# A change to a kernel

A Trainium2 kernel in Tile. Each change is traced through the code before it is run; then its result is given, and at the end why.

## The inputs

From the reference program:

~~~python
D_MODEL = 1024
BATCH = 1
SEQ = 512
DEPTH = 2
GRID_W = 64
CTX_LEN = 256
N_MIXERS = 2
N_SSD_LAYERS = (DEPTH + N_MIXERS - 1) // N_MIXERS
N_GM_LAYERS = DEPTH // N_MIXERS
N_MOD = 9
MACARON_W = 0.5
EPS = 1e-6
FFN_DIM = 2816
SSD_INNER = 2 * D_MODEL
SSD_HEAD_DIM = 64
SSD_HEADS = SSD_INNER // SSD_HEAD_DIM
SSD_GROUPS = 8
SSD_HPG = SSD_HEADS // SSD_GROUPS
SSD_STATE = 128
SSD_CONV = 5
SSD_CHUNK = 128
SSD_CONV_DIM = SSD_INNER + 2 * SSD_GROUPS * SSD_STATE
SSD_PROJ = SSD_INNER + SSD_CONV_DIM + 2 * SSD_HEADS
GM_CHUNK = 128
GM_INNER = 2 * D_MODEL
GM_GROUPS = 8
GM_GROUP_DIM = GM_INNER // GM_GROUPS
kernel_name = 'hybrid_ssd_gmlp_macaron_dit_block'
_first_inputs = setup_inputs
_narrow_inputs = setup_inputs
~~~

The reference program's inputs, by name, type and shape:

~~~text
x: float32 [1, 512, 1024]
c: float32 [1, 1024]
ctx: float32 [1, 256, 1024]
c_ctx: float32 [1024]
ada_w: float32 [2, 1024, 9216]
ada_b: float32 [2, 9216]
norm_g: float32 [2, 6, 1024]
ffn_w_in: float32 [2, 2, 1024, 5632]
ffn_w_out: float32 [2, 2, 2816, 1024]
ssd_w_in: float32 [1, 1024, 6208]
ssd_conv_w: float32 [1, 5, 4096]
ssd_conv_b: float32 [1, 4096]
ssd_dt_bias: float32 [1, 2, 32]
ssd_A_log: float32 [1, 2, 32]
ssd_D: float32 [1, 32]
ssd_norm_g: float32 [1, 2048]
ssd_w_out: float32 [1, 2048, 1024]
gm_w_in: float32 [1, 1024, 4096]
gm_v_g: float32 [1, 2048]
gm_v_b: float32 [1, 2048]
gm_w_s: float32 [1, 8, 128, 128]
gm_b_s: float32 [1, 8, 128]
gm_w_out: float32 [1, 2048, 1024]
~~~

## The kernel

This version passes the check below.

~~~python
import math
from contextlib import ExitStack, contextmanager
from itertools import chain, cycle, repeat
import concourse.bass as bass
import concourse.tile as tile
from concourse import mybir
F32 = mybir.dt.float32
F32R = mybir.dt.float32r
AF = mybir.ActivationFunctionType
ALU = mybir.AluOpType
PSUM = bass.MemoryType.PSUM
DRAM = bass.MemoryType.DRAM
D = 1024
SEQ = 512
CTX = 256
KC = 8
NT = 4
NTC = 2
FF = 2816
NFP = FF // 128
EPS = 1e-6
NG = 8
def f32(ap):
    return ap.bitcast(F32)
def build(tc, I, out, upto=99):
    nc = tc.nc
    es = ExitStack()
    V, S, G, T, Q = nc.vector, nc.scalar, nc.gpsimd, nc.tensor, nc.sync
    def pool(name, bufs=1, space=None, stack=None, side="left"):
        kw = {"side": side} if space is None else {"space": space}
        if space is not DRAM:
            kw["reuse_waits"] = "tile"
        return (stack or es).enter_context(tc.tile_pool(name=name, bufs=bufs, **kw))
    const = pool("const")
    up = pool("up")
    rawp = pool("rawp")
    wp = pool("wp")
    smp = pool("smp")
    psp = pool("psp", 8, PSUM)
    drp = pool("drp", 1, DRAM)
    cnt = [0]
    def nm(s):
        cnt[0] += 1
        return f"{s}_{cnt[0]}"
    def ps_tile(tag="ps", bufs=4):
        return psp.tile([128, 512], F32, tag=tag, name=nm("ps"), bufs=bufs)
    chp = pool("chp")
    def ja(shape=(128, 1024)):
        return chp.tile(list(shape), F32, tag="ja", name=nm("ja"), bufs=3)
    def ub(shape=(128, 1024)):
        return chp.tile(list(shape), F32, tag="ub", name=nm("ub"), bufs=2)
    def sm(n=1):
        return smp.tile([128, n], F32, tag=f"sm{n}", name=nm("sm"), bufs=12)
    NW = 8
    ring = [None]
    def extra_w(p, n, first=()):
        ring[0] = chain(first, cycle([(wp, "w", NW)] * NW + [(p, "w2", n)] * n))
    def w_tile(shape=(128, 1024)):
        p, tag, n = next(ring[0])
        return p.tile(list(shape), F32R, tag=tag, name=nm("w"), bufs=n)
    raws = [None]
    def extra_raw(p, n):
        raws[0] = cycle([(rawp, "raw", 3)] * 3 + [(p, "raw2", n)] * n)
    extra_raw(None, 0)
    def raw_tile(shape=(128, 1024)):
        p, tag, n = next(raws[0])
        return p.tile(list(shape), F32, tag=tag, name=nm("raw"), bufs=n)
    def split(src, h, l, eng=None):
        S.copy(out=h, in_=src)
        (eng or V).tensor_tensor(out=l, in0=src, in1=f32(h), op=ALU.subtract)
    def load_w(dram, shape=(128, 1024), eng=None):
        r = raw_tile(shape)
        Q.dma_start(out=r, in_=dram)
        h, l = w_tile(shape), w_tile(shape)
        split(r, h, l, eng)
        return h, l
    def mm(o, a, b, start, stop):
        T.matmul(o, a, b, start=start, stop=stop)
    sc = const.tile([128, D], F32, name="sc")
    Q.dma_start(out=sc, in_=I["c"].to_broadcast([128, D]))
    S.activation(sc, sc, AF.Silu)
    ident = const.tile([128, 128], F32, name="ident")
    S.dma_start(out=ident, in_=I["consts"][:, :128])
    cols = const.tile([128, 240], F32, name="cols")
    S.dma_start(out=cols, in_=I["cols"])
    ada_b = cols[:, 0:144].rearrange("p (l f) -> p l f", l=2)
    norm_g = cols[:, 144:240].rearrange("p (l s k) -> p l s k", l=2, s=6)
    neghalf = const.tile([128, 2], F32, name="neghalf")
    V.memset(neghalf[:, 0:1], -0.5)
    V.memset(neghalf[:, 1:2], EPS * D)
    nhalf, epsd = neghalf[:, 0:1], neghalf[:, 1:2]
    def load_x(src, stack):
        xp = pool(nm("xp"), stack=stack, side="right")
        ts = [xp.tile([128, D], F32, tag=f"x{t}", name=nm("x")) for t in range(NT)]
        for t in range(NT):
            Q.dma_start(out=ts[t], in_=src[t])
        return ts
    mods = const.tile([128, 2, 72], F32, name="mods")
    modc = const.tile([128, 40], F32, name="modc")
    pre = const.tile([128, 2, 3, 2, 8], F32, name="pre")
    prec = const.tile([128, 2, 2, 8], F32, name="prec")
    gates = const.tile([128, 8], F32, name="gates")
    gcol = const.tile([128, 8], F32, name="gcol")
    uh = up.tile([128, KC, SEQ], F32R, name="uh")
    ul = up.tile([128, KC, SEQ], F32R, name="ul")
    scc_box = [None]
    def ada_tile(l, f):
        r = raw_tile()
        Q.dma_start(out=r, in_=I["ada"][l, f])
        scc = scc_box[0]
        if l == 0 and f < 40 and scc is not None:
            j = ja()
            V.tensor_tensor_reduce(out=j, in0=r, in1=scc, op0=ALU.mult, op1=ALU.add, scale=1.0,
                                   scalar=0.0, accum_out=modc[:, f:f + 1])
        V.tensor_tensor_reduce(out=r, in0=r, in1=sc, op0=ALU.mult, op1=ALU.add, scale=1.0,
                               scalar=0.0, accum_out=mods[:, l, f:f + 1])
        if f % 8 == 7:
            m = f // 8
            fin_mod(l, m, mods[:, l], pre[:, l, m // 3])
            if l == 0 and f < 40 and scc is not None:
                fin_mod(l, m, modc, prec[:, m // 3])
    def fin_mod(l, m, md, dst):
        a = md[:, m * 8:m * 8 + 8]
        s = m // 3
        b = ada_b[:, l, m * 8:m * 8 + 8]
        if m % 3 == 0:
            V.tensor_tensor(out=dst[:, 1, :], in0=a, in1=b, op=ALU.add)
        elif m % 3 == 1:
            V.scalar_tensor_tensor(out=a, in0=a, scalar=1.0, in1=b, op0=ALU.add, op1=ALU.add)
            V.tensor_tensor(out=dst[:, 0, :], in0=a, in1=norm_g[:, l, 2 * s, :], op=ALU.mult)
        else:
            V.tensor_tensor(out=a, in0=a, in1=b, op=ALU.add)
    bgq = [(0, f) for f in range(16, 72)] + [(1, f) for f in range(72)]
    bgpos = [0]
    def bg(n):
        for _ in range(n):
            if bgpos[0] < len(bgq):
                ada_tile(*bgq[bgpos[0]])
                bgpos[0] += 1
    def bg_until(l, m):
        while bgpos[0] + 16 < l * 72 + m * 8 + 8:
            bg(1)
    def gg_row(l, s, md, weight):
        m = 3 * s + 2
        gsb = smp.tile([128, 8], F32, tag="gsb", name=nm("gsb"), bufs=2)
        V.scalar_tensor_tensor(out=gsb, in0=md[:, m * 8:m * 8 + 8], scalar=weight * 32.0,
                               in1=norm_g[:, l, 2 * s + 1, :], op0=ALU.mult, op1=ALU.mult)
        pt = ps_tile()
        T.transpose(out=pt[:8, :128], in_=gsb, identity=ident)
        g8 = smp.tile([8, 128], F32, tag="g8", name=nm("g8"), bufs=2)
        V.tensor_copy(g8, pt[:8, :128])
        d = drp.tile([1, D], F32, name=nm("ggd"))
        Q.dma_start(out=d.rearrange("o (a b) -> (o a) b", a=8), in_=g8)
        row = chp.tile([128, D], F32, tag="row", name=nm("row"), bufs=1)
        Q.dma_start(out=row, in_=d.to_broadcast([128, D]))
        return row
    def post_norm(ps2, x, row, y_extra=None):
        junk = ja()
        ss = sm(2)
        for h in range(2):
            S.activation(junk[:, h * 512:(h + 1) * 512], ps2[h], AF.Square, accum_out=ss[:, h:h + 1])
        v = sm(2)
        G.tensor_tensor(out=v[:, 0:1], in0=ss[:, 0:1], in1=epsd, op=ALU.add)
        G.tensor_tensor(out=v[:, 1:2], in0=v[:, 0:1], in1=ss[:, 1:2], op=ALU.add)
        r = sm()
        G.tensor_tensor(out=r, in0=v[:, 1:2], in1=nhalf, op=ALU.pow)
        for h in range(2):
            hs = slice(h * 512, (h + 1) * 512)
            V.scalar_tensor_tensor(out=junk[:, hs], in0=ps2[h], scalar=r, in1=row[:, hs],
                                   op0=ALU.mult, op1=ALU.mult)
        V.tensor_tensor(out=x, in0=x, in1=junk, op=ALU.add)
        return junk
    def pre_norm(x, ab, dh, dl, t, xr=None):
        xr = ja() if xr is None else xr
        ss, v, r = sm(), sm(), sm()
        S.activation(xr, x, AF.Square, accum_out=ss)
        G.tensor_tensor(out=v, in0=ss, in1=epsd, op=ALU.add)
        G.tensor_tensor(out=r, in0=v, in1=nhalf, op=ALU.pow)
        V.tensor_scalar(xr, x, r, 32.0, op0=ALU.mult, op1=ALU.mult)
        return lambda: to_features(xr, ab, dh, dl, t)
    def to_features(xr, ab, dh, dl, t):
        u = ub((128, KC, 128))
        for q in range(2):
            pt = ps_tile("pb" if q else "ps")
            for k in range(4):
                kk = q * 4 + k
                T.transpose(out=pt[:, k * 128:(k + 1) * 128], in_=xr[:, kk * 128:(kk + 1) * 128], identity=ident)
            for k in range(4):
                kk = q * 4 + k
                pk = pt[:, k * 128:(k + 1) * 128]
                if k % 2:
                    V.tensor_scalar(u[:, kk, :], pk, ab[:, 0, kk:kk + 1], ab[:, 1, kk:kk + 1],
                                    op0=ALU.mult, op1=ALU.add)
                else:
                    S.activation(u[:, kk, :], pk, AF.Identity, scale=ab[:, 0, kk:kk + 1], bias=ab[:, 1, kk:kk + 1])
        ts = slice(t * 128, (t + 1) * 128)
        a = S.copy(out=dh[:, :, ts], in_=u)
        b = V.tensor_tensor(out=dl[:, :, ts], in0=u, in1=f32(dh[:, :, ts]), op=ALU.subtract)
        lasts[:] = [a.ins, b.ins]
    lasts = []
    @contextmanager
    def behind(on):
        with ExitStack() as st:
            for i in lasts if on else ():
                st.enter_context(tc.issue_after(i))
            yield
    def fm_mm(ps, w, uhh, ull, lo, hi):
        wh, wl = w
        wh3, wl3 = (z.rearrange("p (k m) -> p k m", k=KC) for z in (wh, wl))
        for k in range(KC):
            mm(ps, wh3[:, k], uhh[:, k, lo:hi], k == 0, False)
            mm(ps, wh3[:, k], ull[:, k, lo:hi], False, False)
            mm(ps, wl3[:, k], uhh[:, k, lo:hi], False, k == KC - 1)
    posts = []
    def out_gen(src, nch, wdram, toks, post, tail=4, bgn=0, spilled=False, banks=None, inter=None, now=99, slots=None):
        nt = len(toks)
        ps = [[ps_tile(banks or ("pb" if h else "ps")) for h in range(2)] for _ in toks]
        t0, ntok = toks[0] * 128, nt * 128
        def prep_h(cp):
            hh, hl = w_tile((128, 2, ntok)), w_tile((128, 2, ntok))
            if spilled and cp not in spilled:
                hs = raw_tile((128, 2, ntok))
                Q.dma_start(out=hs, in_=src[cp][:, :, t0:t0 + ntok])
            else:
                hs = src[cp][:, :, t0:t0 + ntok]
            split(hs, hh, hl)
            return hh, hl
        def mms(c, w, hx, t):
            (wh, wl), (hh, hl) = w, hx
            i = c % 2
            ts = slice(t * 128, (t + 1) * 128)
            first, last = c == 0, c == nch - 1
            for h in range(2):
                hs = slice(h * 512, (h + 1) * 512)
                mm(ps[t][h], hh[:, i, ts], wh[:, hs], first, False)
                mm(ps[t][h], hh[:, i, ts], wl[:, hs], False, False)
                mm(ps[t][h], hl[:, i, ts], wh[:, hs], False, last)
        held, pend = [], []
        for cp in range(nch // 2):
            if slots and 2 * cp == nch - tail:
                ring[0] = chain(slots, ring[0])
            hx = prep_h(cp)
            for i in range(2):
                c = 2 * cp + i
                w = load_w(wdram[c])
                if c >= nch - tail:
                    held.append((c, w, hx))
                    continue
                for t in range(nt):
                    mms(c, w, hx, t)
                if inter and c % 3 == 2:
                    inter.pop(0)()
                yield
            if 2 * cp < nch - tail:
                bg(bgn)
        for t in range(nt):
            for a in held:
                mms(*a, t)
            if now:
                pend.append(post(toks[t], ps[t]))
                if 0 < t <= now and pend[0]:
                    pend.pop(0)()
            else:
                posts.append(lambda t=t: pend.append(post(toks[t], ps[t])))
                posts.append(lambda: pend.pop(0)())
        if now:
            posts.extend(z for z in pend if z)
    def out_phase(*a, **k):
        for _ in out_gen(*a, **k):
            pass
    def ffn_in(wdram, uhh, ull, ntok, fpool, bgn, nhalf_pairs=2, inter=None, start=None):
        hts = []
        box = [None]
        half = ntok // 2
        def fin(f, pg, pu):
            nb = 1024 // ntok
            if f % nb == 0:
                box[0] = fpool.tile([128, nb, ntok], F32, tag="hT", name=nm("hT"), bufs=11)
            if f % 2 == 0:
                hts.append(box[0][:, f % nb:f % nb + 2, :])
            sil = fpool.tile([128, ntok], F32, tag="sil", name=nm("sil"), bufs=2)
            S.activation(sil, pg[:, :ntok], AF.Silu)
            V.tensor_tensor(out=hts[-1][:, f % 2, :], in0=pu[:, :ntok], in1=sil, op=ALU.mult)
        first = []
        if start:
            nhalf_pairs = len(start)
            for f, (pg, pu) in enumerate(start):
                fin(f, pg, pu)
        for f in range(0 if start else nhalf_pairs):
            first.append((load_w(wdram[2 * f]), load_w(wdram[2 * f + 1]), ps_tile(), ps_tile("pb")))
            for j in range(2):
                fm_mm(first[f][2 + j][:, :half], first[f][j], uhh, ull, 0, half)
                if posts and f + j:
                    posts.pop(0)()
        while posts and not inter:
            posts.pop(0)()
        for f in range(len(first)):
            for j in range(2):
                fm_mm(first[f][2 + j][:, half:ntok], first[f][j], uhh, ull, half, ntok)
            fin(f, *first[f][2:])
        for f in range(nhalf_pairs, NFP):
            with behind(first and f < nhalf_pairs + 2):
                pp = []
                for j in range(2):
                    w = load_w(wdram[2 * f + j])
                    p = ps_tile("pb" if j else "ps")
                    fm_mm(p[:, :ntok], w, uhh, ull, 0, ntok)
                    pp.append(p)
                fin(f, *pp)
                bg(bgn)
            if inter:
                inter.pop(0)()
        return hts
    ucstk = ExitStack()
    ucp = pool("ucp", stack=ucstk, side="right")
    uch = ucp.tile([128, KC, CTX], F32R, name="uch")
    ucl = ucp.tile([128, KC, CTX], F32R, name="ucl")
    xsp = [drp.tile([128, D], F32, name=f"xsp{t}") for t in range(NT)]
    xstk = ExitStack()
    xt = []
    done = [False]
    def dump():
        for t in range(NT):
            Q.dma_start(out=out[t * 128:(t + 1) * 128, :], in_=xt[t])
        done[0] = True
    def ssd(ph, posts):
        main = ExitStack()
        sp = pool("ssd", stack=main)
        extra_w(None, 0)
        cw = sp.tile([128, 32, 6], F32, name="cw")
        Q.dma_start(out=cw, in_=I["conv"].rearrange("p (a b) -> p a b", a=32))
        hcol = sp.tile([64, 2], F32, name="hcol")
        Q.dma_start(out=hcol, in_=I["hcol"])
        ngc = sp.tile([128, 16], F32, name="ngc")
        Q.dma_start(out=ngc, in_=I["ssd_ng"])
        drow = sp.tile([128, 32], F32, name="drow")
        Q.dma_start(out=drow, in_=I["ssd_D"].to_broadcast([128, 32]))
        mk = sp.tile([128, 5, 128], F32R, name="mk")
        mr_ = ja((128, 5, 128))
        Q.dma_start(out=mr_, in_=I["consts"].rearrange("p (a b) -> p a b", a=6)[:, 1:, :])
        S.copy(out=mk, in_=mr_)
        mle, mge, mgt, mlt, mone = (mk[:, i, :] for i in range(5))
        le, ge = f32(mle), f32(mge)
        eps256 = sp.tile([128, 1], F32, name="eps256")
        V.memset(eps256, EPS * 256)
        acol = sp.tile([64, 1], F32, name="acol")
        S.activation(acol, hcol[:, 1:2], AF.Exp)
        V.tensor_scalar(acol, acol, -1.0, None, op0=ALU.mult)
        def tl(shape, tag, bufs, dt=F32):
            return sp.tile(list(shape), dt, tag=tag, name=nm(tag), bufs=bufs)
        r = raw_tile((128, KC, 64))
        Q.dma_start(out=r, in_=I["ssd_wdt"].rearrange("p (k m) -> p k m", k=KC))
        wdh, wdl = w_tile((128, KC, 64)), w_tile((128, KC, 64))
        split(r, wdh, wdl)
        def steps_mm(hh, ll, n):
            ps = ps_tile()
            for k in range(KC):
                mm(ps[:64, :n], wdh[:, k], hh[:, k, :], k == 0, False)
                mm(ps[:64, :n], wdh[:, k], ll[:, k, :], False, False)
                mm(ps[:64, :n], wdl[:, k], hh[:, k, :], False, k == KC - 1)
            return ps
        def steps(ps, n, full):
            ncn = n // 128
            z = ja((128, 2, SEQ))
            w = ja((128, 2, SEQ))
            z0, z1, w0, w1 = z[:64, 0, :n], z[:64, 1, :n], w[:64, 0, :n], w[:64, 1, :n]
            V.tensor_scalar(z0, ps[:64, :n], hcol[:, 0:1], None, op0=ALU.add)
            V.scalar_tensor_tensor(out=z1, in0=z0, scalar=-1.0, in1=z0, op0=ALU.mult, op1=ALU.min)
            S.activation(z1, z1, AF.Exp)
            V.tensor_scalar(w0, z1, 2.0, None, op0=ALU.add)
            V.reciprocal(out=w0, in_=w0)
            V.tensor_tensor(out=z1, in0=z1, in1=w0, op=ALU.mult)
            V.tensor_tensor(out=w0, in0=z1, in1=z1, op=ALU.mult)
            V.tensor_scalar(w1, w0, 1.0 / 17, None, op0=ALU.mult)
            for d in (15, 13, 11, 9, 7, 5, 3):
                V.scalar_tensor_tensor(out=w1, in0=w1, scalar=1.0 / d, in1=w0, op0=ALU.add, op1=ALU.mult)
            V.scalar_tensor_tensor(out=w1, in0=w1, scalar=1.0, in1=z1, op0=ALU.add, op1=ALU.mult)
            V.tensor_scalar(z0, z0, 0.0, None, op0=ALU.max)
            V.scalar_tensor_tensor(out=z0, in0=w1, scalar=2.0, in1=z0, op0=ALU.mult, op1=ALU.add)
            V.tensor_scalar(z1, z0, acol, None, op0=ALU.mult)
            pt = ps_tile("pb")
            for c in range(ncn):
                T.transpose(out=pt[:, c * 64:c * 64 + 64], in_=z0[:, c * 128:(c + 1) * 128], identity=ident[:64, :64])
                T.transpose(out=pt[:, 256 + c * 64:320 + c * 64], in_=z1[:, c * 128:(c + 1) * 128],
                            identity=ident[:64, :64])
            f = "x" if full else "c"
            dt = tl((128, 2, ncn, 32), "dt" + f, 1)
            da = ub((128, 2, ncn, 32))
            S.copy(out=dt.rearrange("p a c h -> p c a h"),
                   in_=pt[:, :ncn * 64].rearrange("p (c a h) -> p c a h", c=ncn, a=2))
            S.copy(out=da.rearrange("p a c h -> p c a h"),
                   in_=pt[:, 256:256 + ncn * 64].rearrange("p (c a h) -> p c a h", c=ncn, a=2))
            dah = tl((128, 2, ncn, 32), "dah" + f, 1, F32R)
            dal = tl((128, 2, ncn, 32), "dal" + f, 1, F32R)
            split(da, dah, dal)
            m = ncn * 32
            p1, p2 = ps_tile("pb"), ps_tile("pb")
            def cum(o, mask, a):
                mm(o, mask, dah[:, a].rearrange("p c h -> p (c h)"), True, False)
                mm(o, mask, dal[:, a].rearrange("p c h -> p (c h)"), False, True)
            cum(p1[:, 0:m], mgt, 0)
            cum(p1[:, m:2 * m], mlt, 1)
            cum(p2[:, 0:m], mone, 0)
            cum(p2[:, m:2 * m], mone, 1)
            dec = tl((128, 2, ncn, 32), "dec" + f, 1)
            cd = tl((128, 2, ncn, 32), "cd" + f, 1)
            fl = "p a c h -> p (a c h)"
            ed = None
            if full:
                cum(p1[:, 2 * m:3 * m], mle, 0)
                cum(p1[:, 3 * m:4 * m], mge, 1)
                ed = tl((128, 2, ncn, 32), "ed" + f, 1)
                S.activation(ed.rearrange(fl), p1[:, 2 * m:4 * m], AF.Exp)
            S.activation(dec.rearrange(fl), p1[:, :2 * m], AF.Exp)
            S.activation(cd.rearrange(fl), p2[:, :2 * m], AF.Exp)
            V.tensor_tensor(out=dec, in0=dec, in1=dt, op=ALU.mult)
            return dict(dt=dt, dah=dah, dal=dal, dec=dec, cd=cd, ed=ed)
        def conv(ps, n, j, dst):
            acc = tl((128, SEQ), "acc", 2)[:, :n]
            S.activation(acc, ps[:, :n], AF.Copy, scale=cw[:, j, 2:3])
            for k in (1, 3, 0, 4):
                sh = k - 2
                lo, hi = max(0, -sh), min(n, n - sh)
                V.scalar_tensor_tensor(out=acc[:, lo:hi], in0=ps[:, lo + sh:hi + sh], scalar=cw[:, j, k:k + 1],
                                       in1=acc[:, lo:hi], op0=ALU.mult, op1=ALU.add)
            S.activation(dst, acc, AF.Silu, bias=cw[:, j, 5:6])
        def token_major(xa, xb, B, c):
            cs = slice(c * 128, (c + 1) * 128)
            pt = ps_tile("pb")
            for i, z in enumerate((xa, xb, B)):
                T.transpose(out=pt[:, i * 128:(i + 1) * 128], in_=z[:, cs], identity=ident)
            tok = tl((128, 384), "tok", 6)
            S.copy(out=tok, in_=pt[:, :384])
            return tok
        def hb(ap):
            return ap[:, :, None].to_broadcast([128, 4, 64])
        def v4(ap):
            return ap.rearrange("p (h q) -> p h q", h=4)
        def state(tok, st, c, g, dirs):
            gs = slice(4 * g, 4 * g + 4)
            xs = tl((128, 2, 256), "xs", 2)
            for d in dirs:
                V.tensor_tensor(out=v4(xs[:, d]), in0=v4(tok[:, :256]), in1=hb(st["dec"][:, d, c, gs]), op=ALU.mult)
            ps = ps_tile("pb")
            if len(dirs) == 2:
                mm(ps, tok[:, 256:384], xs.rearrange("p a b -> p (a b)"), True, True)
            else:
                mm(ps[:, dirs[0] * 256:dirs[0] * 256 + 256], tok[:, 256:384], xs[:, dirs[0]], True, True)
            return ps
        def step(dst, h, st, d, c, g, ps):
            gs = slice(4 * g, 4 * g + 4)
            V.tensor_tensor(out=v4(dst), in0=v4(h), in1=hb(st["cd"][:, d, c, gs]), op=ALU.mult)
            V.tensor_tensor(out=dst, in0=dst, in1=ps[:, d * 256:d * 256 + 256], op=ALU.add)
        WL = (G, V, V, V, V, G)
        class Grp:
            pass
        def stage_a(g):
            o = Grp()
            o.g = g
            o.cv, o.cvc, o.ex, o.pc, o.y, o.tok, o.sb = [None] * 4, [], [], {}, {}, {}, {}
            yield o
            wz = [load_w(I["ssd_z"][g, i], eng=WL[4 + i]) for i in range(2)]
            o.zs = ja((128, NT, 256))
            for tp in range(2):
                p = ps_tile()
                for ti in range(2):
                    t = 2 * tp + ti
                    ts = slice(t * 128, (t + 1) * 128)
                    q = p[:, ti * 256:ti * 256 + 256]
                    for k in range(KC):
                        zh, zl = (z.rearrange("p (k m) -> p k m", k=4)[:, k % 4] for z in wz[k // 4])
                        mm(q, uh[:, k, ts], zh, k == 0, False)
                        mm(q, uh[:, k, ts], zl, False, False)
                        mm(q, ul[:, k, ts], zh, False, k == KC - 1)
                S.activation(o.zs[:, 2 * tp:2 * tp + 2, :], p.rearrange("p (a b) -> p a b", a=2), AF.Silu)
                yield
            for j in (3, 0, 1, 2):
                w = load_w(I["ssd_w"][g, j], eng=WL[j])
                p = ps_tile()
                fm_mm(p, w, uh, ul, 0, SEQ)
                d = tl((128, SEQ), "cv" if j < 2 else "bc", 3 if j < 2 else 4)
                conv(p, SEQ, 4 * g + j, d)
                o.cv[j] = d
                if j < 3:
                    yield
                    p = ps_tile()
                    fm_mm(p[:, :CTX], w, uch, ucl, 0, CTX)
                    d = tl((128, CTX), "cvc", 3)
                    conv(p, CTX, 4 * g + j, d)
                    o.cvc.append(d)
                yield
        def decay(o, c):
            gs = slice(4 * o.g, 4 * o.g + 4)
            pe = ps_tile("pb")
            n = 0
            for d, (ml, mr) in enumerate(((mgt, le), (mlt, ge))):
                for part in ("dah", "dal"):
                    R = tl((128, 4, 128), "R", 4, F32R)
                    G.tensor_tensor(out=R, in0=mr[:, None, :].to_broadcast([128, 4, 128]),
                                    in1=f32(sx[part][:, d, c, gs])[:, :, None].to_broadcast([128, 4, 128]),
                                    op=ALU.mult)
                    mm(pe, ml, R.rearrange("p h i -> p (h i)"), n == 0, n == 3)
                    n += 1
            ex = tl((128, 4, 128), "ex", 5)
            S.activation(ex.rearrange("p h i -> p (h i)"), pe, AF.Exp)
            o.ex.append(ex)
        def ctx_tok(o):
            o.tks = [token_major(*o.cvc, c) for c in range(NTC)]
        def ctx_states(o):
            g = o.g
            hst_ = [ub((128, 2, 2, 256)) for _ in range(2)]
            def hst(c, d=None):
                a = hst_[c // 2][:, c % 2]
                return a.rearrange("p a b -> p (a b)") if d is None else a[:, d]
            o.hst = hst
            pss = [state(o.tks[c], sc_, c, g, (0, 1)) for c in range(NTC)]
            step(hst(0, 0), pss[0][:, :256], sc_, 0, 1, g, pss[1])
            step(hst(3, 1), pss[1][:, 256:], sc_, 1, 0, g, pss[0])
            o.yt = tl((128, 2, SEQ), "yt", 2)
        def lat_tok(o, c):
            o.tok[c] = token_major(o.cv[0], o.cv[1], o.cv[2], c)
        def lat_states(o, c):
            g, hst = o.g, o.hst
            dirs = (0,) if c == 0 else ((1,) if c == 3 else (0, 1))
            sb = o.sb[c] = state(o.tok[c], sx, c, g, dirs)
            if c == 3:
                step(hst(2, 1), hst(3, 1), sx, 1, 3, g, sb)
                return
            step(hst(c + 1, 0), hst(c, 0), sx, 0, c, g, sb)
            if c == 2:
                step(hst(1, 1), hst(2, 1), sx, 1, 2, g, sb)
                step(hst(0, 1), hst(1, 1), sx, 1, 1, g, o.sb[1])
        def s1(o, c):
            g = o.g
            cs = slice(c * 128, (c + 1) * 128)
            gs = slice(4 * g, 4 * g + 4)
            ex = o.ex[c]
            w1 = tl((128, 4, 128), "wm", 2)
            G.tensor_tensor(out=w1, in0=le[:, None, :].to_broadcast([128, 4, 128]),
                            in1=sx["dt"][:, 0, c, gs][:, :, None].to_broadcast([128, 4, 128]), op=ALU.mult)
            for h in range(4):
                V.scalar_tensor_tensor(out=w1[:, h], in0=ge, scalar=sx["dt"][:, 1, c, 4 * g + h:4 * g + h + 1],
                                       in1=w1[:, h], op0=ALU.mult, op1=ALU.add)
            pc = ps_tile("pb")
            mm(pc[:, 256:384], o.cv[2][:, cs], o.cv[3][:, cs], True, True)
            V.tensor_tensor(out=ex, in0=ex, in1=w1, op=ALU.mult)
            V.tensor_tensor(out=ex, in0=ex, in1=pc[:, None, 256:384].to_broadcast([128, 4, 128]), op=ALU.mult)
            o.pc[c] = pc
        def s2(o, c):
            g, tok, pd, ex = o.g, o.tok[c], o.pc[c], o.ex[c]
            cs = slice(c * 128, (c + 1) * 128)
            gs = slice(4 * g, 4 * g + 4)
            for h in range(4):
                mm(pd[:, h * 64:h * 64 + 64], ex[:, h, :], tok[:, h * 64:h * 64 + 64], True, True)
            po = ps_tile("pb")
            mm(po, o.cv[3][:, cs], o.hst(c), True, True)
            y1, y2 = tl((128, 256), "y", 6), tl((128, 256), "y", 6)
            y3 = tl((128, 256), "y3", 1)
            G.tensor_tensor(out=v4(y3), in0=v4(tok[:, :256]), in1=hb(drow[:, gs]), op=ALU.mult)
            V.tensor_tensor(out=v4(y1), in0=v4(po[:, :256]), in1=hb(sx["ed"][:, 0, c, gs]), op=ALU.mult)
            V.tensor_tensor(out=v4(y2), in0=v4(po[:, 256:]), in1=hb(sx["ed"][:, 1, c, gs]), op=ALU.mult)
            V.tensor_tensor(out=y1, in0=y1, in1=y2, op=ALU.add)
            V.tensor_tensor(out=y1, in0=y1, in1=pd[:, :256], op=ALU.add)
            V.tensor_tensor(out=y1, in0=y1, in1=y3, op=ALU.add)
            V.tensor_tensor(out=y1, in0=y1, in1=o.zs[:, c], op=ALU.mult)
            ss, v, rr = sm(), sm(), sm()
            S.activation(y2, y1, AF.Square, accum_out=ss)
            G.tensor_tensor(out=v, in0=ss, in1=eps256, op=ALU.add)
            G.tensor_tensor(out=rr, in0=v, in1=nhalf, op=ALU.pow)
            V.tensor_scalar(y1, y1, rr, 16.0, op0=ALU.mult, op1=ALU.mult)
            o.y[c] = y1
        def s3(o, c):
            cs = slice(c * 128, (c + 1) * 128)
            y1 = o.y[c]
            pt = ps_tile("pb")
            for i in range(2):
                T.transpose(out=pt[:, i * 128:i * 128 + 128], in_=y1[:, i * 128:i * 128 + 128], identity=ident)
            for i in range(2):
                S.activation(o.yt[:, i, cs], pt[:, i * 128:i * 128 + 128], AF.Copy,
                             scale=ngc[:, 2 * o.g + i:2 * o.g + i + 1])
        yts = [drp.tile([128, 2, SEQ], F32, name=nm("yts")) for _ in range(NG)]
        def group(o, fill, n, p):
            fill()
            if p:
                s3(p, 2)
            fill()
            if p:
                s2(p, 3)
            ctx_tok(o)
            fill()
            ctx_states(o)
            if n:
                decay(n, 0)
            lat_tok(o, 0)
            lat_tok(o, 3)
            fill()
            if p:
                finish(p)
            lat_states(o, 0)
            lat_states(o, 3)
            lat_tok(o, 1)
            lat_tok(o, 2)
            s1(o, 0)
            fill()
            lat_states(o, 1)
            lat_states(o, 2)
            s1(o, 1)
            fill()
            s2(o, 0)
            s1(o, 2)
            if n:
                decay(n, 1)
            fill()
            s2(o, 1)
            s1(o, 3)
            fill()
            s3(o, 0)
            s2(o, 2)
            if n:
                decay(n, 2)
            fill()
            s3(o, 1)
            if n:
                decay(n, 3)
        def finish(o):
            s3(o, 3)
            Q.dma_start(out=yts[o.g], in_=o.yt)
        px = steps_mm(uh, ul, SEQ)
        gen = stage_a(0)
        o = next(gen)
        next(gen)
        while posts:
            posts.pop(0)()
        next(gen)
        sx = steps(px, SEQ, True)
        sc_ = steps(steps_mm(uch, ucl, CTX), CTX, False)
        for c in range(NT):
            decay(o, c)
        for _ in gen:
            pass
        bg_until(0, 5)
        row = gg_row(0, 1, mods[:, 0], 1.0)
        def post1(t, ps2):
            return pre_norm(xt[t], pre[:, 0, 2], uh, ul, t, post_norm(ps2, xt[t], row))
        def out_proj(o):
            n1 = 12
            ps = [[ps_tile("ps") for h in range(2)] for t in range(2)]
            def prep_h(cp, lo, hi):
                shape = (128, 2, hi - lo)
                hh, hl = w_tile(shape), w_tile(shape)
                if cp == o.g:
                    hs = o.yt
                else:
                    hs = raw_tile(shape)
                    Q.dma_start(out=hs, in_=yts[cp][:, :, lo:hi])
                split(hs, hh, hl)
                return hh, hl
            def mms(c, w, hx, t, off, first, last):
                (wh, wl), (hh, hl) = w, hx
                i, ts = c % 2, slice(t * 128 - off, t * 128 - off + 128)
                for h in range(2):
                    hs = slice(h * 512, (h + 1) * 512)
                    mm(ps[t][h], hh[:, i, ts], wh[:, hs], c == first, False)
                    mm(ps[t][h], hh[:, i, ts], wl[:, hs], False, False)
                    mm(ps[t][h], hl[:, i, ts], wh[:, hs], False, c == last)
            for c in range(n1):
                if c % 2 == 0:
                    hx = prep_h(c // 2, 0, 256)
                w = load_w(I["ssd_out"][c])
                for t in (0, 1):
                    mms(c, w, hx, t, 0, 0, 15)
                yield
            ps += [[ps_tile("pb") for h in range(2)] for t in range(2)]
            for c in range(n1, 16):
                if c % 2 == 0:
                    hx = prep_h(c // 2, 0, SEQ)
                w = load_w(I["ssd_out"][c])
                for t in range(NT):
                    mms(c, w, hx, t, 0, 0 if t < 2 else n1, 15 if t < 2 else n1 - 1)
            yield
            pend = [post1(t, ps[t]) for t in (0, 1)]
            held = []
            for c in range(n1):
                if c == n1 - 6:
                    ring[0] = repeat((sw, "w2", 18))
                if c % 2 == 0:
                    hx = prep_h(c // 2, 256, SEQ)
                w = load_w(I["ssd_out"][c])
                if c >= n1 - 6:
                    held.append((c, w, hx))
                    continue
                for t in (2, 3):
                    mms(c, w, hx, t, 256, n1, n1 - 1)
                if c in (2, 4):
                    pend.pop(0)()
            for t in (2, 3):
                for a in held:
                    mms(*a, t, 256, n1, n1 - 1)
                posts.append(post1(t, ps[t]))
        prev = None
        for g in range(NG):
            if g + 1 < NG:
                gen = stage_a(g + 1)
                nxt = next(gen)
                group(o, lambda: next(gen, None), nxt, prev)
                for _ in gen:
                    pass
                prev, o = o, nxt
            else:
                ucstk.close()
                xt[:] = load_x(xsp, xstk)
                og = out_proj(o)
                def fill():
                    next(og)
                group(o, fill, None, prev)
                fill()
                s3(o, 2)
                s2(o, 3)
                for _ in range(2):
                    fill()
                finish(o)
                bg_until(0, 7)
                fill()
        main.close()
        sw = pool("ssdw", stack=ph)
        extra_raw(sw, 2)
        for _ in og:
            pass
        extra_raw(None, 0)
        if upto == 2:
            dump()
    def first_pairs(fpool, scc):
        def slot():
            return fpool.tile([128, D], F32, tag="hT", name=nm("st"), bufs=11)
        def ada(f):
            r = slot()
            Q.dma_start(out=r, in_=I["ada"][0, f])
            return r
        a0 = [ada(8), ada(0)]
        xt[:] = load_x([I["x"][t * 128:(t + 1) * 128, :] for t in range(NT)], xstk)
        xr = []
        for t in range(NT):
            z = slot()
            ss, v, r = sm(), sm(), sm()
            S.activation(z, xt[t], AF.Square, accum_out=ss)
            G.tensor_tensor(out=v, in0=ss, in1=epsd, op=ALU.add)
            G.tensor_tensor(out=r, in0=v, in1=nhalf, op=ALU.pow)
            V.tensor_scalar(z, xt[t], r, 32.0, op0=ALU.mult, op1=ALU.mult)
            xr.append(z)
        acc = [ps_tile("pb" if f % 2 else "ps") for f in range(6)]
        m0, p0 = mods[:, 0], pre[:, 0, 0]
        for k in range(KC):
            at = a0 if k == 0 else [ada(8 + k), ada(k)]
            for f, r in zip((8 + k, k), at):
                V.tensor_tensor_reduce(out=ub(), in0=r, in1=sc, op0=ALU.mult, op1=ALU.add, scale=1.0,
                                       scalar=0.0, accum_out=m0[:, f:f + 1])
                G.tensor_tensor(out=r, in0=r, in1=scc, op=ALU.mult)
                S.activation(r, r, AF.Copy, accum_out=modc[:, f:f + 1])
            a = m0[:, 8 + k:9 + k]
            gs, sh = p0[:, 0, k:k + 1], p0[:, 1, k:k + 1]
            V.scalar_tensor_tensor(out=a, in0=a, scalar=1.0, in1=ada_b[:, 0, 8 + k:9 + k], op0=ALU.add, op1=ALU.add)
            V.tensor_tensor(out=gs, in0=a, in1=norm_g[:, 0, 0, k:k + 1], op=ALU.mult)
            V.tensor_tensor(out=sh, in0=m0[:, k:k + 1], in1=ada_b[:, 0, k:k + 1], op=ALU.add)
            rw = raw_tile((128, 768))
            Q.dma_start(out=rw, in_=I["ffn_in0"][k])
            wh, wl = w_tile((128, 768)), w_tile((128, 768))
            split(rw, wh, wl)
            pt = ps_tile("pb" if k % 2 else "ps")
            for t in range(NT):
                T.transpose(out=pt[:, t * 128:(t + 1) * 128], in_=xr[t][:, k * 128:(k + 1) * 128], identity=ident)
            u = ja((128, SEQ))
            V.tensor_scalar(u, pt, gs, sh, op0=ALU.mult, op1=ALU.add)
            split(u, uh[:, k], ul[:, k])
            for f in range(6):
                fs = slice(f * 128, (f + 1) * 128)
                mm(acc[f], wh[:, fs], uh[:, k], k == 0, False)
                mm(acc[f], wh[:, fs], ul[:, k], False, False)
                mm(acc[f], wl[:, fs], uh[:, k], False, k == KC - 1)
        for m in range(2):
            fin_mod(0, m, modc, prec[:, 0])
        return [(acc[2 * f], acc[2 * f + 1]) for f in range(3)]
    with ExitStack() as ph:
        cp_ = pool("ctxp", stack=ph)
        extra_w(cp_, 3)
        fpool = pool("ffn", stack=ph)
        scc = cp_.tile([128, D], F32, name="scc")
        S.dma_start(out=scc, in_=I["c_ctx"].to_broadcast([128, D]))
        S.activation(scc, scc, AF.Silu)
        scc_box[0] = scc
        first = first_pairs(fpool, scc)
        hts = ffn_in(I["ffn_in"][0], uh, ul, SEQ, fpool, 2, start=first)
        bg_until(0, 4)
        row = gg_row(0, 0, mods[:, 0], 0.5)
        for t in range(NTC):
            x = ja()
            Q.dma_start(out=x, in_=I["ctx"][t * 128:(t + 1) * 128, :])
            pre_norm(x, prec[:, 0], uch, ucl, t)()
        def post0(t, ps2):
            j = post_norm(ps2, xt[t], row)
            Q.dma_start(out=xsp[t], in_=xt[t])
            return pre_norm(xt[t], pre[:, 0, 1], uh, ul, t, j)
        out_phase(hts, NFP, I["ffn_out"][0], range(NT), post0, tail=2, bgn=1, now=1)
        hts = ffn_in(I["ffn_in"][0], uch, ucl, CTX, fpool, 0, 0, posts)
        xstk.close()
        ctx_t = [ub() for _ in range(NTC)]
        for t in range(NTC):
            Q.dma_start(out=ctx_t[t], in_=I["ctx"][t * 128:(t + 1) * 128, :])
        rowc = gg_row(0, 0, modc, 0.5)
        def postc(t, ps2):
            return pre_norm(ctx_t[t], prec[:, 1], uch, ucl, t, post_norm(ps2, ctx_t[t], rowc))
        out_phase(hts, NFP, I["ffn_out"][0], range(NTC), postc, tail=2, now=0)
    with ExitStack() as ph:
        ssd(ph, posts)
    def ffn(l, s, nxt, last=False):
        with ExitStack() as ph:
            fpool = pool(nm("ffn"), stack=ph)
            extra_w(fpool, 8)
            hts = ffn_in(I["ffn_in"][2 * l + s // 2], uh, ul, SEQ, fpool, 2)
            bg_until(l, 3 * s + 2)
            if nxt is not None:
                bg_until(nxt[0], 3 * nxt[1] + 1)
            row = gg_row(l, s, mods[:, l], 0.5)
            def post(t, ps2):
                j = post_norm(ps2, xt[t], row)
                if nxt is not None:
                    return pre_norm(xt[t], pre[:, nxt[0], nxt[1]], uh, ul, t, j)
                if last:
                    Q.dma_start(out=out[t * 128:(t + 1) * 128, :], in_=xt[t])
            hs, w2 = (fpool, "hT", 11), (fpool, "w2", 8)
            out_phase(hts, NFP, I["ffn_out"][2 * l + s // 2], range(NT), post, tail=6, bgn=1, now=2,
                      slots=[hs] * 8 + [w2] * 8 + [hs] * 2)
    def gmlp():
        with ExitStack() as ph:
            hp = pool("gmh", stack=ph)
            main = ExitStack()
            gp = pool("gm", stack=main)
            extra_w(gp, 1)
            def tl(shape, tag, bufs, dt=F32):
                return gp.tile(list(shape), dt, tag=tag, name=nm(tag), bufs=bufs)
            wst = tl((128, NG, 128), "wst", 1)
            Q.dma_start(out=wst, in_=I["gm_ws"].rearrange("p (g i) -> p g i", g=NG))
            bsr = tl((128, NG, 128), "bsr", 1)
            Q.dma_start(out=bsr, in_=I["gm_bs"].to_broadcast([128, D]).rearrange("p (g i) -> p g i", g=NG))
            gv = tl((128, NT, 2 * D), "gv", 1)
            epsl = tl((128, 1), "epsl", 1)
            V.memset(epsl, EPS * 2048)
            sums = tl((128, NT, 4), "sums", 1)
            for fb in range(4):
                ps = [ps_tile("pb" if (fb if fb else t) % 2 else "ps") for t in range(NT)]
                wk = [None] * 4
                for ts4, kp in [(x, k) for x in (((0, 1), (2, 3)) if fb == 0 else (range(NT),)) for k in range(4)]:
                    if wk[kp] is None:
                        wk[kp] = load_w(I["gm_v"][fb, kp])
                    if kp == 0 and ts4[0] == 2:
                        while posts:
                            posts.pop(0)()
                    wh, wl = wk[kp]
                    for i in range(2):
                        k = 2 * kp + i
                        a, b = wh[:, i * 512:(i + 1) * 512], wl[:, i * 512:(i + 1) * 512]
                        for t in ts4:
                            ts = slice(t * 128, (t + 1) * 128)
                            mm(ps[t], uh[:, k, ts], a, k == 0, False)
                            mm(ps[t], uh[:, k, ts], b, False, False)
                            mm(ps[t], ul[:, k, ts], a, False, k == KC - 1)
                    if kp in (0, 2) and fb == 0 and ts4[0] == 0:
                        posts.pop(0)()
                for t in range(NT):
                    S.activation(gv[:, t, fb * 512:(fb + 1) * 512], ps[t], AF.Gelu_apprx_tanh,
                                 accum_out=sums[:, t, fb:fb + 1])
                bg(4)
            mr = []
            for t in range(NT):
                mu, ss = sm(), sm(2)
                V.tensor_reduce(out=mu, in_=sums[:, t], op=ALU.add, axis=mybir.AxisListType.X)
                V.tensor_scalar(mu, mu, -1.0 / 2048, None, op0=ALU.mult)
                for h in range(2):
                    j = ub()
                    S.activation(j, gv[:, t, h * D:(h + 1) * D], AF.Square, bias=mu, accum_out=ss[:, h:h + 1])
                v, r = sm(2), sm()
                G.tensor_tensor(out=v[:, 0:1], in0=ss[:, 0:1], in1=epsl, op=ALU.add)
                G.tensor_tensor(out=v[:, 1:2], in0=v[:, 0:1], in1=ss[:, 1:2], op=ALU.add)
                G.tensor_tensor(out=r, in0=v[:, 1:2], in1=nhalf, op=ALU.pow)
                V.tensor_scalar(r, r, math.sqrt(2048.0), None, op0=ALU.mult)
                mr.append((mu, r))
            for h in range(2):
                vgb = []
                for nme in ("gm_vg", "gm_vb"):
                    r = ja()
                    Q.dma_start(out=r, in_=I[nme][:, h * D:(h + 1) * D].to_broadcast([128, D]))
                    vgb.append(r)
                for t in range(NT):
                    a = gv[:, t, h * D:(h + 1) * D]
                    V.tensor_scalar(a, a, *mr[t], op0=ALU.add, op1=ALU.mult)
                    V.tensor_tensor(out=a, in0=a, in1=vgb[0], op=ALU.mult)
                    V.tensor_tensor(out=a, in0=a, in1=vgb[1], op=ALU.add)
            hts = []
            for f in range(16):
                w = load_w(I["gm_u"][f])
                p = ps_tile()
                fm_mm(p, w, uh, ul, 0, SEQ)
                gu = tl((128, SEQ), "gu", 2)
                S.activation(gu, p, AF.Gelu_apprx_tanh)
                q = ps_tile("pb")
                for c in range(NT):
                    mm(q[:, c * 128:(c + 1) * 128], gv[:, c, f * 128:(f + 1) * 128], wst[:, f // 2, :], True, True)
                if f % 2 == 0:
                    hts.append(hp.tile([128, 2, SEQ], F32, tag="hT", name=nm("hT"), bufs=8))
                o = hts[-1][:, f % 2, :]
                o3 = o.rearrange("p (c i) -> p c i", c=NT)
                V.tensor_tensor(out=o3, in0=q.rearrange("p (c i) -> p c i", c=NT),
                                in1=bsr[:, f // 2, None, :].to_broadcast([128, NT, 128]), op=ALU.add)
                V.tensor_tensor(out=o, in0=o, in1=gu, op=ALU.mult)
                bg(2)
            bg_until(1, 7)
            row = gg_row(1, 1, mods[:, 1], 1.0)
            def post(t, ps2):
                return pre_norm(xt[t], pre[:, 1, 2], uh, ul, t, post_norm(ps2, xt[t], row))
            main.close()
            gw = pool("gmw", stack=ph)
            extra_w(gw, 12)
            hs, w2 = (hp, "hT", 8), (gw, "w2", 12)
            out_phase(hts, 16, I["gm_out"], range(NT), post, tail=6, bgn=1, now=2, slots=[hs] * 5 + [w2] * 12 + [hs])
    steps_ = [lambda: ffn(0, 2, (1, 0)), lambda: ffn(1, 0, (1, 1)), gmlp, lambda: ffn(1, 2, None, True)]
    for i, f in enumerate(steps_):
        if upto >= 3 + i:
            f()
            if upto == 3 + i:
                dump()
    xstk.close()
    es.close()
def consts():
    import numpy as np
    i = np.arange(128)
    t, j = i[:, None], i[None, :]
    m = [t == j, t <= j, t >= j, t > j, t < j, t >= 0 * j]
    return np.concatenate([np.broadcast_to(z, (128, 128)) for z in m], 1).astype(np.float32)
def layout(inputs):
    import numpy as np
    A = {k: np.asarray(v) for k, v in inputs.items()}
    c = np.ascontiguousarray
    R = {}
    R["x"] = A["x"].reshape(SEQ, D)
    R["c"] = A["c"].reshape(1, D)
    R["ctx"] = A["ctx"].reshape(CTX, D)
    R["c_ctx"] = A["c_ctx"].reshape(1, D)
    R["consts"] = consts()
    R["ada"] = A["ada_w"].transpose(0, 2, 1).reshape(2, 72, 128, D)
    R["cols"] = np.concatenate([
        A["ada_b"].reshape(2 * 72, 128).T,
        A["norm_g"].reshape(2 * 6 * 8, 128).T,
    ], 1)
    w = A["ffn_w_in"].reshape(4, KC, 128, 2, NFP, 128)
    R["ffn_in"] = w.transpose(0, 4, 3, 2, 1, 5).reshape(4, 2 * NFP, 128, KC * 128)
    R["ffn_in0"] = w[0].transpose(0, 1, 3, 2, 4)[:, :, :3].reshape(KC, 128, 768)
    R["ffn_out"] = A["ffn_w_out"].reshape(4, NFP, 128, D)
    w = A["ssd_w_in"][0].reshape(KC, 128, -1)
    xbc = w[:, :, 2048:6144]
    xs = xbc[:, :, :2048].reshape(KC, 128, NG, 2, 128)
    bb = xbc[:, :, 2048:3072].reshape(KC, 128, NG, 1, 128)
    cc = xbc[:, :, 3072:].reshape(KC, 128, NG, 1, 128)
    R["ssd_w"] = np.concatenate([xs, bb, cc], 3).transpose(2, 3, 1, 0, 4).reshape(NG, 4, 128, KC * 128)
    z = w[:, :, :2048].reshape(2, 4, 128, NG, 256)
    R["ssd_z"] = z.transpose(3, 0, 2, 1, 4).reshape(NG, 2, 128, 1024)
    R["ssd_wdt"] = w[:, :, 6144:].transpose(1, 0, 2).reshape(128, KC * 64)
    cv = np.concatenate([A["ssd_conv_w"][0], A["ssd_conv_b"]], 0)
    cx = cv[:, :2048].reshape(6, NG, 2, 128)
    cb = cv[:, 2048:3072].reshape(6, NG, 1, 128)
    cc = cv[:, 3072:].reshape(6, NG, 1, 128)
    R["conv"] = np.concatenate([cx, cb, cc], 2).transpose(3, 1, 2, 0).reshape(128, 32 * 6)
    R["hcol"] = np.stack([A["ssd_dt_bias"][0].reshape(64), A["ssd_A_log"][0].reshape(64)], 1)
    R["ssd_ng"] = A["ssd_norm_g"][0].reshape(16, 128).T
    R["ssd_D"] = A["ssd_D"].reshape(1, 32)
    R["ssd_out"] = A["ssd_w_out"][0].reshape(16, 128, D)
    w = A["gm_w_in"][0].reshape(KC, 128, 2, 2048)
    R["gm_u"] = w[:, :, 0].reshape(KC, 128, 16, 128).transpose(2, 1, 0, 3).reshape(16, 128, D)
    R["gm_v"] = w[:, :, 1].reshape(4, 2, 128, 4, 512).transpose(3, 0, 2, 1, 4).reshape(4, 4, 128, D)
    R["gm_vg"] = A["gm_v_g"].reshape(1, 2048)
    R["gm_vb"] = A["gm_v_b"].reshape(1, 2048)
    R["gm_ws"] = A["gm_w_s"][0].transpose(2, 0, 1).reshape(128, NG * 128)
    R["gm_bs"] = A["gm_b_s"].reshape(1, NG * 128)
    R["gm_out"] = A["gm_w_out"][0].reshape(16, 128, D)
    return {k: c(v) for k, v in R.items()}
def program(arrays, upto=99):
    import concourse.bacc as _bacc
    nc = _bacc.Bacc("TRN2", target_bir_lowering=False, num_devices=1)
    I = {k: nc.dram_tensor(f"in_{k}", v.shape, mybir.dt.from_np(v.dtype), kind="ExternalInput").ap()
         for k, v in arrays.items()}
    out = nc.dram_tensor("out_0", (SEQ, D), F32, kind="ExternalOutput").ap()
    with tile.TileContext(nc) as tc:
        build(tc, I, out, upto)
    return nc
def kernel(**inputs):
    from concourse.bass_utils import run_bass_kernel_spmd
    arrays = layout(inputs)
    nc = program(arrays)
    r = run_bass_kernel_spmd(nc, [{f"in_{k}": v for k, v in arrays.items()}], core_ids=[0])
    return r.results[0]["out_0"].reshape(1, SEQ, D)
~~~

## The check

Each version is built for the chip and then run in the instruction-level simulator with its race detector on. The run must end, and the outputs must be finite and agree with the reference within bounds. A version can fail by a data race, a semaphore race, a deadlock, NaN or inf, wrong values, a read of memory that it has not written, or a refusal by the build. The simulator fills memory that was never written with NaN and refuses most reads of bytes that still belong to an earlier tile. Tile gives a tile its slot at its first write; tiles of one tag take their slots in the order in which the code first writes them, while other ready work may be reordered; a deadlock over slots is found when the kernel is built.

## Change 1, to the kernel above

~~~diff
--- before.py
+++ after.py
@@ -256,15 +256,10 @@
         for t in range(nt):
             for a in held:
                 mms(*a, t)
-            if now:
-                pend.append(post(toks[t], ps[t]))
-                if 0 < t <= now and pend[0]:
-                    pend.pop(0)()
-            else:
-                posts.append(lambda t=t: pend.append(post(toks[t], ps[t])))
-                posts.append(lambda: pend.pop(0)())
-        if now:
-            posts.extend(z for z in pend if z)
+            pend.append(post(toks[t], ps[t]))
+            if 0 < t <= now and pend[0]:
+                pend.pop(0)()
+        posts.extend(z for z in pend if z)
     def out_phase(*a, **k):
         for _ in out_gen(*a, **k):
             pass
@@ -629,10 +624,11 @@
         gen = stage_a(0)
         o = next(gen)
         next(gen)
-        while posts:
-            posts.pop(0)()
+        sx = steps(px, SEQ, True)
+        posts.pop(0)()
         next(gen)
-        sx = steps(px, SEQ, True)
+        posts.pop(0)()
+        next(gen)
         sc_ = steps(steps_mm(uch, ucl, CTX), CTX, False)
         for c in range(NT):
             decay(o, c)
@@ -808,7 +804,8 @@
         rowc = gg_row(0, 0, modc, 0.5)
         def postc(t, ps2):
             return pre_norm(ctx_t[t], prec[:, 1], uch, ucl, t, post_norm(ps2, ctx_t[t], rowc))
-        out_phase(hts, NFP, I["ffn_out"][0], range(NTC), postc, tail=2, now=0)
+        out_phase(hts, NFP, I["ffn_out"][0], range(NTC), postc, tail=4, now=0,
+                  slots=[(fpool, "hT", 11)] * 9 + [(cp_, "w2", 3)] * 3)
     with ExitStack() as ph:
         ssd(ph, posts)
     def ffn(l, s, nxt, last=False):
~~~

### Trace

1. The diff, hunk by hunk.
   - Hunk 1 (`out_gen`): the `now=0` branch with lambdas is gone. `post(...)` now runs inside the phase for every token tile, and the returned closures go to `posts`. This touches tag `ja` (3 slots), `sm`, the `ub` tiles `ctx_t`, and PSUM `ps`/`pb`.
   - Hunk 2 (`ssd`): both pops used to precede `steps(px, SEQ, True)`. Now `steps` comes first, then pop, `next(gen)`, pop, `next(gen)`, then the context steps. The tags it shares with the deferred closures are `ja`, `ub`, `ps`, `pb`.
   - Hunk 3: the context out phase gets `tail=4` and `slots` of nine `hT` plus three `w2`.

2. Does the rewritten tail of `out_gen` behave for the other callers?
   - With `now=1` and four tiles: t=0 appends, t=1 appends and pops one, t=2 and t=3 append. Three closures go to `posts`, as before.
   - With `now=2`, t=1 and t=2 pop, leaving two.
   - For `last=True`, `post` returns None. `pend[0]` is None, nothing is called, and the filter drops all of them.
   - These callers are unchanged.

3. How many closures reach `ssd`? The three from `post0` are consumed by `if inter: inter.pop(0)()` during the 22 trips of the context `ffn_in`. The guard `while posts and not inter` does not drain them earlier. The context phase, with `now=0`, never meets `0 < t <= now`, so exactly two closures are left. Two `posts.pop(0)()` match, so there is no pop from an empty list.

4. Do the slots of hunk 3 fit?
   - `nch - tail` = 18, so the chain is put in front at cp=9.
   - Tiles drawn from there: cp 9 takes 2 for `prep_h` and 2×2 for weights, and cp 10 takes the same, 12 in all. That equals 9 + 3.
   - Context `hT` tiles hold 1024/256 = 4 chunks each, so there are 6 tiles. At cp=9 the tiles for chunks 16-19 and 20-21 are still live, and the first four are finished.
   - 11 − 2 = 9 slots are free or become free, exactly the nine requested. The three `w2` slots hold earlier tiles whose matmuls precede these.
   - A shape of [128, 1024] F32R is 4096 bytes, as is [128, 4, 256] F32. For `prep_h`, (128, 2, 256) is smaller. No space is added.
   - This place holds.

5. Do the `ctx_t` tiles in `ub` (2 slots) cause trouble? They are written after the three `to_features` of `post0`. Their last reads are `S.activation(xr, x, AF.Square...)` and `V.tensor_scalar(xr, x, r, 32.0...)` in `pre_norm`, now inside the phase. Both slots are therefore released before `ssd`. The deferred closure reads only `xr`, which is the `junk` returned by `post_norm`.

6. So what stays live across the boundary? `postc` passes `post_norm(...)` as `xr`, a `ja` tile. The closure `lambda: to_features(xr, ab, dh, dl, t)` reads it later through `T.transpose(... in_=xr[...])`. After the context phase, two `ja` tiles are live: junk0 and junk1. Tag `ja` has `bufs=3`.

7. `ja` tiles in `ssd`, in order of first write.
   - `mr_` takes the third slot and is released after `S.copy(out=mk, in_=mr_)`.
   - `stage_a(0)`: the second `next(gen)` makes `o.zs = ja((128, NT, 256))` and writes its first half by `S.activation(o.zs[:, 2 * tp...`. It can take the slot left by `mr_`.
   - `o.zs` is read in `s2` at `in1=o.zs[:, c]` for c up to 3, far later, so it stays live.
   - Now junk0, junk1 and `o.zs` fill all three slots.
   - Next is `steps`: `z = ja((128, 2, SEQ))`, first written by `V.tensor_scalar(z0, ps[:64, :n], hcol[:, 0:1], ...)`. No slot is free. `w` needs one more after that.

8. Can junk0 be released while `z` waits, by reordering the transposes ahead? The pop for t=0 is written after `steps`. `to_features` uses two PSUM tiles, `ps_tile("pb" if q else "ps")`.
   - q=0 has tag `ps`. Apart from tag order behind `px` and the z-gate tile it could go early, so transposes 0-3 may run.
   - q=1 has tag `pb`. `steps` makes `pt = ps_tile("pb")`, then p1 and p2, also `pb`, before it in the code. Tiles of one tag are first written in code order, so the q=1 tile cannot be written until `pt` has been.
   - `pt` is first written by `T.transpose(... in_=z0[...])`, which needs `z`.

9. The cycle: `z` waits for a `ja` slot. The slot of junk0 waits for transposes 4-7 of its `to_features`. Those wait for their `pb` tile to take its turn after `pt`. `pt` waits for `z0`. Junk1 is no exit, since its own q=1 tile stands behind the same `pt`, and `o.zs` is needed by `s2`, later still. The same holds through `ub`: `da = ub(...)` of `steps` comes before `u` of `to_features` and depends on `pt`.

10. Did the earlier order avoid this? There the two lambdas per tile ran `post` and `to_features` before `steps`. Junk0 and junk1 came and went while `o.zs` was live, and then `z` and `w` took the two free slots: 1 + 2 = 3. The new order needs 2 + 1 + 2 = 5 of 3.

11. Remaining places. The third plain `next(gen)` in `ssd` finishes tp=1, and the fourth runs j=3. That one skips the branch `if j < 3`, so `uch` is not read there. `steps_mm(uch, ucl, CTX)` follows both pops, so `uch` would be complete for it. No data fault arises from the moved reads.

12. Weighing: the `hT` count is exact but sufficient, and the moved reads are ordered. The slot cycle over `ja` and `pb` is certain on any schedule that keeps per-tag order, and it is found when the kernel is built, before any value is computed. The forecast is a deadlock over slots.

Verdict before the run: it deadlocks (chance of passing: 4 in 100).

### Result

The version deadlocked.

~~~text
DeadlockException: Deadlock detected!
Tile ja_852_5014 (needed by I-5016, InstTensorScalarPtr from kernel.py::362) is waiting for a slot of tag 'ja' of pool 'chp' (bufs=3); all of that tag's slots are held by ja_817_4828, ja_824_4871, ja_850_4963.
Tile w_946_5566 (needed by I-5568, InstTensorCopy from kernel.py::69) is waiting for a slot of tag 'w' of pool 'wp' (bufs=8); all of that tag's slots are held by w_833_4914, w_834_4915, w_914_5340, w_915_5341, w_923_5412, w_924_5413, w_932_5484, w_933_5485.
Tile raw_981_5772 (needed by I-5773, InstDMACopy from kernel.py::73) is waiting for a slot of tag 'raw' of pool 'rawp' (bufs=3); all of that tag's slots are held by raw_945_5564, raw_948_5570, raw_958_5689.
If the tiles on a line above must be live at the same time, raise bufs= for their tag or give some of them another tag.
  line 993, in kernel: nc = program(arrays)
  line 987, in program: with tile.TileContext(nc) as tc:
~~~

## Trying a fix

Steps 7 to 9 found this: `ja_852_5014` is `z` of `steps`, and `ja_817_4828`, `ja_824_4871`, `ja_850_4963` are the two junks and `o.zs`. The `w` and `raw` waits follow from it. `z` and `w` need slots outside `ja`; `ub` keeps the new order.

~~~diff
--- before.py
+++ after.py
@@ -357,6 +357,6 @@
         def steps(ps, n, full):
             ncn = n // 128
-            z = ja((128, 2, SEQ))
-            w = ja((128, 2, SEQ))
+            z = ub((128, 2, SEQ))
+            w = ub((128, 2, SEQ))
             z0, z1, w0, w1 = z[:64, 0, :n], z[:64, 1, :n], w[:64, 0, :n], w[:64, 1, :n]
             V.tensor_scalar(z0, ps[:64, :n], hcol[:, 0:1], None, op0=ALU.add)
~~~

Both `ctx_t` tiles are finished inside the phase, so `z` and `w` take the two `ub` slots. `w` is last read before the transposes, so `da` takes its slot, and the deferred `u` tiles follow once `z` and `da` end. The context `steps` repeats this after both pops. `ub` slots already hold 1024 floats, so no space is added. The remaining risk is a later fault, hidden until now, from `tail=4` and the moved reads. Chance of passing: 88 in 100.

The patched version passed the check.

The pass confirms that moving `z` and `w` out of `ja` cures the fault with all three hunks in place; no hunk was run alone, and the version was not run on a chip. It gives up a little freedom in `ub`, where `z` of the first `steps` waits for a `ctx_t` slot. "`z` and `w` need slots outside `ja`" is too strict: two pops before `steps` would also free `ja`, at the cost of the new order.

## Why change 1 failed

The deciding rule is the given one: tiles of one tag are first written in code order. It puts the `pb` tile of each deferred `to_features` behind `pt`, so a `junk` cannot leave before `z0` exists, while `o.zs` is kept until `s2`.

In the starting kernel, `while posts:` ran `post` and `to_features` before `steps`, so the release of each `junk` waited on nothing in `steps`, and `z` and `w` could take the slots after it.

On a chip. The build stops while the instructions are being ordered, so no program exists and nothing reaches a chip.

The trace in hindsight. The forecast was right, and steps 6 to 9 decided it. Two side statements are false, and the wording of a third is loose.
- Step 1: "both pops used to precede" `steps` is right in order but loose in number. The old code had a `while posts:` loop over four lambdas, two per tile.
- Step 5: the closure "reads only `xr`". It also reads `ab` and `ident`.
- Step 9: "The same holds through `ub`". `u` is written from PSUM after the transposes, and `junk` is last read by those transposes, so its release does not wait for `u`. Only the `pb` order closes the cycle.

The patched version keeps the `hT` slots of step 4 and passes.

To carry over. When a change defers closures past code that takes tiles of the same tag, count the tiles the closures keep alive together with the new requests. Then check whether their release waits on anything that itself needs the blocked tile, such as the turn of a second tag.
